# Timing of the slot-position evacuation for the first token tile in the last layer's grouped routing

A Trainium2 kernel in Tile, reviewed for correctness before it was run.

## The reference

~~~python
import math
import jax, jax.numpy as jnp
from jax import lax
import numpy as np
D_MODEL = 1024
BATCH = 1
SEQ = 256
DEPTH = 2
GRID_W = 64
CTX_LEN = 256
RMS_EPS = 1e-6
ROPE_BASE = 10000.0
N_MOD = 6
RET_HEADS = 4
RET_DK = 64
RET_DV = 128
RET_CHUNK = 128
CONV_WIDTH = 512
MLA_HEADS = 8
MLA_Q_RANK = 384
MLA_KV_RANK = 256
MLA_NOPE = 64
MLA_ROPE = 32
MLA_V = 64
ATTN_BLOCK = 128
N_BRANCH = 3
N_EXPERTS = 16
N_GROUPS = 4
EXPERTS_PER_GROUP = N_EXPERTS // N_GROUPS
TOP_K = 2
D_EXPERT = 512
IN_SIZES = (RET_HEADS * RET_DK, RET_HEADS * RET_DK, RET_HEADS * RET_DV, RET_HEADS * RET_DV,
            CONV_WIDTH, CONV_WIDTH, CONV_WIDTH, MLA_Q_RANK, MLA_KV_RANK, MLA_ROPE, N_BRANCH * D_MODEL)
IN_COLS = sum(IN_SIZES)
kernel_name = "hybrid_retention_conv_mla_moe_dit"
def split_cols(p):
    out = []
    off = 0
    for s in IN_SIZES:
        out.append(p[..., off:off + s])
        off += s
    return out
def rms_norm(x, w):
    xf = x.astype(jnp.float32)
    y = xf * lax.rsqrt(jnp.mean(xf * xf, axis=-1, keepdims=True) + RMS_EPS)
    return (y * w.astype(jnp.float32)).astype(x.dtype)
def rotary(x, pos):
    half = x.shape[-1] // 2
    inv = ROPE_BASE ** (-jnp.arange(half, dtype=jnp.float32) / half)
    ang = pos.astype(jnp.float32)[:, None] * inv[None, :]
    cos = jnp.cos(ang)[None, :, None, :]
    sin = jnp.sin(ang)[None, :, None, :]
    xf = x.astype(jnp.float32)
    x1, x2 = xf[..., :half], xf[..., half:]
    return jnp.concatenate([x1 * cos - x2 * sin, x2 * cos + x1 * sin], axis=-1).astype(x.dtype)
def axial_rotary(x, rows, cols):
    half = x.shape[-1] // 2
    return jnp.concatenate([rotary(x[..., :half], rows), rotary(x[..., half:], cols)], axis=-1)
def ret_split(p, dim, pos):
    b, l, _ = p.shape
    t = p.reshape(b, l, RET_HEADS, dim)
    if pos is not None:
        t = rotary(t, pos)
    return t.astype(jnp.float32)
def retention_chunked(q, k, v, log_g, s0, strict):
    b, l, h, dk = q.shape
    dv = v.shape[-1]
    n = l // RET_CHUNK
    qc = q.reshape(b, n, RET_CHUNK, h, dk)
    kc = k.reshape(b, n, RET_CHUNK, h, dk)
    vc = v.reshape(b, n, RET_CHUNK, h, dv)
    idx = jnp.arange(RET_CHUNK, dtype=jnp.float32)
    rel = idx[:, None] - idx[None, :]
    keep = (rel > 0) if strict else (rel >= 0)
    decay = jnp.where(keep[None], jnp.exp(log_g[:, None, None] * jnp.maximum(rel, 0.0)[None]), 0.0)
    scores = jnp.einsum('bnihd,bnjhd->bnhij', qc, kc) * decay[None, None]
    inner = jnp.einsum('bnhij,bnjhe->bnihe', scores, vc)
    zeta = jnp.exp(log_g[None, :] * (RET_CHUNK - 1 - idx)[:, None])
    u = jnp.einsum('bnjhd,bnjhe->nbhde', kc * zeta[None, None, :, :, None], vc)
    chunk_decay = jnp.exp(log_g * RET_CHUNK)[None, :, None, None]
    def step(s, u_n):
        return chunk_decay * s + u_n, s
    _, s_prev = lax.scan(step, s0, u)
    xi = jnp.exp(log_g[None, :] * (idx + 1.0)[:, None])
    cross = jnp.einsum('bnihd,nbhde->bnihe', qc * xi[None, None, :, :, None], s_prev)
    return (inner + cross).reshape(b, l, h, dv)
def ret_final_state(k, v, log_g, reverse):
    l = k.shape[1]
    pos = jnp.arange(l, dtype=jnp.float32)
    dist = pos if reverse else (l - 1.0 - pos)
    w = jnp.exp(dist[:, None] * log_g[None, :])
    return jnp.einsum('blhd,blhe->bhde', k * w[None, :, :, None], v)
def retention_bidir(q, k, v, log_gf, log_gb, s_f, s_b):
    y_f = retention_chunked(q, k, v, log_gf, s_f, False)
    y_b = retention_chunked(jnp.flip(q, 1), jnp.flip(k, 1), jnp.flip(v, 1), log_gb, s_b, True)
    return y_f + jnp.flip(y_b, 1)
def ret_output(y, pg, gn_w, w_o):
    b, l = y.shape[:2]
    yn = y * lax.rsqrt(jnp.mean(y * y, axis=-1, keepdims=True) + RMS_EPS)
    yn = yn.reshape(b, l, -1) * gn_w.astype(jnp.float32)
    return (jax.nn.silu(pg) * yn.astype(pg.dtype)) @ w_o
def short_conv(pb, pc, px, conv_w):
    u = pc * px
    up = jnp.pad(u, ((0, 0), (1, 1), (0, 0)))
    y = up[:, :-2] * conv_w[:, 0] + up[:, 1:-1] * conv_w[:, 1] + up[:, 2:] * conv_w[:, 2]
    return pb * y
def mla_queries(pq, q_norm, w_uq, rows, cols):
    b, l, _ = pq.shape
    q = (rms_norm(pq, q_norm) @ w_uq).reshape(b, l, MLA_HEADS, MLA_NOPE + MLA_ROPE)
    qn, qr = q[..., :MLA_NOPE], q[..., MLA_NOPE:]
    if rows is not None:
        qr = axial_rotary(qr, rows, cols)
    return qn, qr
def mla_keys(pkv, pkr, kv_norm, w_ukv, rows, cols):
    b, l, _ = pkv.shape
    kv = (rms_norm(pkv, kv_norm) @ w_ukv).reshape(b, l, MLA_HEADS, MLA_NOPE + MLA_V)
    kn, v = kv[..., :MLA_NOPE], kv[..., MLA_NOPE:]
    kr = pkr.reshape(b, l, 1, MLA_ROPE)
    if rows is not None:
        kr = axial_rotary(kr, rows, cols)
    return kn, kr, v
def mla_attend(qn, qr, kn, kr, v):
    scale = (MLA_NOPE + MLA_ROPE) ** -0.5
    s = jnp.einsum('bqhd,bkhd->bhqk', qn, kn) + jnp.einsum('bqhr,bkr->bhqk', qr, kr[:, :, 0])
    p = jax.nn.softmax(s.astype(jnp.float32) * scale, axis=-1).astype(v.dtype)
    o = jnp.einsum('bhqk,bkhd->bqhd', p, v)
    return o.reshape(o.shape[0], o.shape[1], -1)
def mla_attend_blocked(qn, qr, kn, kr, v):
    b, l = qn.shape[:2]
    nb = l // ATTN_BLOCK
    def to_blocks(t):
        return t.reshape(b, nb, ATTN_BLOCK, *t.shape[2:]).swapaxes(0, 1)
    out = lax.map(lambda qs: mla_attend(qs[0], qs[1], kn, kr, v), (to_blocks(qn), to_blocks(qr)))
    return out.swapaxes(0, 1).reshape(b, l, -1)
def merge_branches(pgate, y_ret, y_conv, y_mla, w_out):
    g = jax.nn.sigmoid(pgate.reshape(*pgate.shape[:-1], N_BRANCH, D_MODEL))
    m = g[..., 0, :] * y_ret + g[..., 1, :] * y_conv + g[..., 2, :] * y_mla
    return m @ w_out
def moe(h, w_router, router_bias, w1, w3, w2):
    shp = h.shape
    t = h.reshape(-1, shp[-1])
    scores = jax.nn.sigmoid((t @ w_router).astype(jnp.float32))
    biased = scores + router_bias.astype(jnp.float32)
    grp = biased.reshape(-1, N_GROUPS, EXPERTS_PER_GROUP)
    group_score = jnp.sum(lax.top_k(grp, TOP_K)[0], axis=-1)
    g_sel = jnp.argmax(group_score, axis=-1)
    in_grp = jnp.take_along_axis(grp, g_sel[:, None, None], axis=1)[:, 0]
    idx = g_sel[:, None] * EXPERTS_PER_GROUP + lax.top_k(in_grp, TOP_K)[1]
    w = jnp.take_along_axis(scores, idx, axis=1)
    w = w / jnp.sum(w, axis=-1, keepdims=True)
    gate = jnp.sum(jax.nn.one_hot(idx, N_EXPERTS, dtype=jnp.float32) * w[..., None], axis=1).astype(h.dtype)
    out = jnp.zeros_like(t)
    for e in range(N_EXPERTS):
        he = (jax.nn.silu(t @ w1[e]) * (t @ w3[e])) @ w2[e]
        out = out + gate[:, e:e + 1] * he
    return out.reshape(shp)
def trunk_layer(x, xc, silu_c, silu_cc, rows, cols, pos, w_ada, b_ada, norm1, norm2, w_in,
                ret_decay, ret_gn, w_ret_o, conv_w, w_conv_o, mla_q_norm, w_uq, mla_kv_norm,
                w_ukv, w_mla_o, w_out, w_router, router_bias, w1, w3, w2, update_ctx):
    mod_x = jnp.split((silu_c @ w_ada + b_ada)[:, None, :], N_MOD, axis=-1)
    mod_c = jnp.split((silu_cc @ w_ada + b_ada)[None, None, :], N_MOD, axis=-1)
    hx = rms_norm(x, norm1) * (1.0 + mod_x[1]) + mod_x[0]
    hc = rms_norm(xc, norm1) * (1.0 + mod_c[1]) + mod_c[0]
    px = split_cols(hx @ w_in)
    pc = split_cols(hc @ w_in)
    log_gf = jax.nn.log_sigmoid(ret_decay[0].astype(jnp.float32))
    log_gb = jax.nn.log_sigmoid(ret_decay[1].astype(jnp.float32))
    kc = ret_split(pc[1], RET_DK, None) * (RET_DK ** -0.5)
    vc = ret_split(pc[2], RET_DV, None)
    s_f = ret_final_state(kc, vc, log_gf, False)
    s_b = ret_final_state(kc, vc, log_gb, True)
    qx = ret_split(px[0], RET_DK, pos)
    kx = ret_split(px[1], RET_DK, pos) * (RET_DK ** -0.5)
    vx = ret_split(px[2], RET_DV, None)
    y_ret = ret_output(retention_bidir(qx, kx, vx, log_gf, log_gb, s_f, s_b), px[3], ret_gn, w_ret_o)
    y_conv = short_conv(px[4], px[5], px[6], conv_w) @ w_conv_o
    kn_c, kr_c, v_c = mla_keys(pc[8], pc[9], mla_kv_norm, w_ukv, None, None)
    kn_x, kr_x, v_x = mla_keys(px[8], px[9], mla_kv_norm, w_ukv, rows, cols)
    qn_x, qr_x = mla_queries(px[7], mla_q_norm, w_uq, rows, cols)
    kn = jnp.concatenate([kn_c, kn_x], axis=1)
    kr = jnp.concatenate([kr_c, kr_x], axis=1)
    v = jnp.concatenate([v_c, v_x], axis=1)
    y_mla = mla_attend_blocked(qn_x, qr_x, kn, kr, v) @ w_mla_o
    x_mid = x + mod_x[2] * merge_branches(px[10], y_ret, y_conv, y_mla, w_out)
    h2x = rms_norm(x_mid, norm2) * (1.0 + mod_x[4]) + mod_x[3]
    if update_ctx:
        zero = jnp.zeros_like(s_f)
        qc = ret_split(pc[0], RET_DK, None)
        yc_ret = ret_output(retention_bidir(qc, kc, vc, log_gf, log_gb, zero, zero), pc[3], ret_gn, w_ret_o)
        yc_conv = short_conv(pc[4], pc[5], pc[6], conv_w) @ w_conv_o
        qn_c, qr_c = mla_queries(pc[7], mla_q_norm, w_uq, None, None)
        yc_mla = mla_attend(qn_c, qr_c, kn_c, kr_c, v_c) @ w_mla_o
        xc_mid = xc + mod_c[2] * merge_branches(pc[10], yc_ret, yc_conv, yc_mla, w_out)
        h2c = rms_norm(xc_mid, norm2) * (1.0 + mod_c[4]) + mod_c[3]
        n_ctx = xc.shape[1]
        f = moe(jnp.concatenate([h2c, h2x], axis=1), w_router, router_bias, w1, w3, w2)
        return x_mid + mod_x[5] * f[:, n_ctx:], xc_mid + mod_c[5] * f[:, :n_ctx]
    return x_mid + mod_x[5] * moe(h2x, w_router, router_bias, w1, w3, w2), xc
def setup_inputs(seed: int = 0) -> dict:
    key = jax.random.key(seed)
    ks = jax.random.split(key, 32)
    f32 = jnp.float32
    def nrm(k, shape, scale):
        return jax.random.normal(k, shape, f32) * scale
    base_decay = jnp.log(2.0 ** (5.0 + jnp.arange(RET_HEADS, dtype=f32)) - 1.0)
    return {
        'x': nrm(ks[0], (BATCH, SEQ, D_MODEL), 1.0),
        'c': nrm(ks[1], (BATCH, D_MODEL), 1.0),
        'ctx': nrm(ks[2], (BATCH, CTX_LEN, D_MODEL), 1.0),
        'c_ctx': nrm(ks[3], (D_MODEL,), 1.0),
        'w_ada': nrm(ks[4], (DEPTH, D_MODEL, N_MOD * D_MODEL), 0.5 * D_MODEL ** -0.5),
        'b_ada': nrm(ks[5], (DEPTH, N_MOD * D_MODEL), 0.02),
        'norm1': 1.0 + nrm(ks[6], (DEPTH, D_MODEL), 0.05),
        'norm2': 1.0 + nrm(ks[7], (DEPTH, D_MODEL), 0.05),
        'w_in': nrm(ks[8], (DEPTH, D_MODEL, IN_COLS), D_MODEL ** -0.5),
        'ret_decay': base_decay[None, None, :] + nrm(ks[9], (DEPTH, 2, RET_HEADS), 0.1),
        'ret_gn': 1.0 + nrm(ks[10], (DEPTH, RET_HEADS * RET_DV), 0.05),
        'w_ret_o': nrm(ks[11], (DEPTH, RET_HEADS * RET_DV, D_MODEL), (RET_HEADS * RET_DV) ** -0.5),
        'conv_w': nrm(ks[12], (DEPTH, CONV_WIDTH, 3), 3.0 ** -0.5),
        'w_conv_o': nrm(ks[13], (DEPTH, CONV_WIDTH, D_MODEL), CONV_WIDTH ** -0.5),
        'mla_q_norm': 1.0 + nrm(ks[14], (DEPTH, MLA_Q_RANK), 0.05),
        'w_uq': nrm(ks[15], (DEPTH, MLA_Q_RANK, MLA_HEADS * (MLA_NOPE + MLA_ROPE)), MLA_Q_RANK ** -0.5),
        'mla_kv_norm': 1.0 + nrm(ks[16], (DEPTH, MLA_KV_RANK), 0.05),
        'w_ukv': nrm(ks[17], (DEPTH, MLA_KV_RANK, MLA_HEADS * (MLA_NOPE + MLA_V)), MLA_KV_RANK ** -0.5),
        'w_mla_o': nrm(ks[18], (DEPTH, MLA_HEADS * MLA_V, D_MODEL), (MLA_HEADS * MLA_V) ** -0.5),
        'w_out': nrm(ks[19], (DEPTH, D_MODEL, D_MODEL), D_MODEL ** -0.5),
        'w_router': nrm(ks[20], (D_MODEL, N_EXPERTS), D_MODEL ** -0.5),
        'router_bias': nrm(ks[21], (N_EXPERTS,), 0.01),
        'w1': nrm(ks[22], (DEPTH, N_EXPERTS, D_MODEL, D_EXPERT), D_MODEL ** -0.5),
        'w3': nrm(ks[23], (DEPTH, N_EXPERTS, D_MODEL, D_EXPERT), D_MODEL ** -0.5),
        'w2': nrm(ks[24], (DEPTH, N_EXPERTS, D_EXPERT, D_MODEL), D_EXPERT ** -0.5),
        'final_norm': 1.0 + nrm(ks[25], (D_MODEL,), 0.05),
    }
def reference(x, c, ctx, c_ctx, w_ada, b_ada, norm1, norm2, w_in, ret_decay, ret_gn, w_ret_o,
              conv_w, w_conv_o, mla_q_norm, w_uq, mla_kv_norm, w_ukv, w_mla_o, w_out,
              w_router, router_bias, w1, w3, w2, final_norm):
    n_tok = x.shape[1]
    n_rows = n_tok // GRID_W
    pos = jnp.arange(n_tok, dtype=jnp.int32)
    rows = jnp.repeat(jnp.arange(n_rows, dtype=jnp.int32), GRID_W)
    cols = pos - rows * GRID_W
    silu_c = jax.nn.silu(c)
    silu_cc = jax.nn.silu(c_ctx)
    xc = ctx
    for l in range(DEPTH):
        x, xc = trunk_layer(x, xc, silu_c, silu_cc, rows, cols, pos, w_ada[l], b_ada[l], norm1[l], norm2[l],
                            w_in[l], ret_decay[l], ret_gn[l], w_ret_o[l], conv_w[l], w_conv_o[l],
                            mla_q_norm[l], w_uq[l], mla_kv_norm[l], w_ukv[l], w_mla_o[l], w_out[l],
                            w_router, router_bias, w1[l], w3[l], w2[l], l < DEPTH - 1)
    return rms_norm(x, final_norm)
_drawn_inputs = setup_inputs
def setup_inputs(seed=0):
    import zlib
    import numpy as np
    out = dict(_drawn_inputs(seed))
    spreads = {}
    factors = {'ret_gn': 3.972, 'mla_q_norm': 8.0, 'mla_kv_norm': 4.624}
    for name, (base, spread) in spreads.items():
        noise = np.random.default_rng([zlib.crc32(name.encode()), seed]).standard_normal(out[name].shape)
        drawn = base * np.exp(spread * noise) if base else spread * noise
        out[name] = __import__('jax').numpy.asarray(drawn.astype(out[name].dtype))
    for name, factor in factors.items():
        out[name] = (out[name] * factor).astype(out[name].dtype)
    return out
~~~

## The kernel before

This version deadlocked:

~~~text
DeadlockException: Deadlock detected!
Tile eraw_2391_12052 (needed by I-12053, InstDMACopy from kernel.py::913) is waiting for a slot of tag 'eraw' of pool 'me1' (bufs=5); all of that tag's slots are held by eraw_2213_11195, eraw_2214_11197, eraw_2215_11199, eraw_2216_11201, eraw_2217_11203.
Tile eraw_2407_12113 (needed by I-12114, InstDMACopy from kernel.py::913) is waiting for a slot of tag 'eraw2' of pool 'mg1' (bufs=6); all of that tag's slots are held by eraw_2272_11559, eraw_2273_11561, eraw_2274_11563, eraw_2275_11565, eraw_2276_11567, eraw_2277_11569.
Tile eraw_2435_12218 (needed by I-12219, InstDMACopy from kernel.py::913) is waiting for a slot of tag 'mr41' of pool 'me1' (bufs=1); all of that tag's slots are held by eraw_2353_11902.
Tile mr_2499_12480 (needed by I-12481, InstDMACopy from kernel.py::248) is waiting for a slot of tag 'mr21' of pool 'me1' (bufs=1); all of that tag's slots are held by ohr_11825.
Tile fn_2500_12482 (needed by I-12483, InstDMACopy from kernel.py::1709) is waiting for a slot of tag 'fn' of pool 'mf1' (bufs=1); all of that tag's slots are held by fn_2355_11910.
Tile eraw_2440_12232 (needed by I-12233, InstDMACopy from kernel.py::913) is waiting for a slot of tag 'mr31' of pool 'me1' (bufs=1); all of that tag's slots are held by eraw_2354_11904.
[cut]
~~~

Parts that the change does not touch are left out, as marked.

~~~python
import math
from contextlib import ExitStack, nullcontext
import numpy as np
import concourse.bass as bass
import concourse.tile as tile
from concourse import mybir
from concourse._compat import with_exitstack
F32 = mybir.dt.float32
F32R = mybir.dt.float32r
F16 = mybir.dt.float16
I32 = mybir.dt.int32
AF = mybir.ActivationFunctionType
ALU = mybir.AluOpType
AX = mybir.AxisListType
P = 128
D = 1024
KD = D // P
L = 256
NTOK = 2 * L
GRID_W = 64
DEPTH = 2
NE = 16
NG = 4
DE = 512
CAP = 112
LAST = 3
FLAG = 10
MID = 1
AHEAD = (8, 18)
LA = 2
ND = (1, 0)
FOR = (160, 192)
REST = (152, 24)
NEH = 4
EPS = 1e-6
MLA_H = 8
MLA_SCALE = (64 + 32) ** -0.5
C_Q, C_K, C_V, C_PG, C_PB, C_PC, C_PX = 0, 256, 512, 1024, 1536, 2048, 2560
C_PQ, C_PKV, C_PKR, C_GATE = 3072, 3456, 3712, 3744
_CW = [("ident", 128), ("perm_r", 128), ("perm_m", 128), ("ones", 128), ("cos_r", 256), ("sin_r", 256),
       ("cos_m", 256), ("sin_m", 256), ("delta", 384),
       ("tri", 128), ("iota", 128), ("iota512", 512), ("tokid", 4), ("ew", 16), ("gw", 4), ("ecap", 16), ("low", 16), ("e1", 16)]
_CO = {}
# ... lines 44 to 47 left out
CWIDTH = _off
C_MOE = _CO["tri"][0]
# ... lines 50 to 92 left out
def tile_hybrid(ctx, tc, x, c, ctxt, c_ctx, w_ada, b_ada, norm1, norm2, w_in, ret_decay, ret_gn, w_ret_o,
# ... lines 94 to 96 left out
    PS = bass.MemoryType.PSUM
    V, A, G, TE = nc.vector, nc.scalar, nc.gpsimd, nc.tensor
    def pool(name, side="left", space=None):
# ... lines 100 to 104 left out
        return tc.tile_pool(**kw)
# ... lines 106 to 110 left out
    def small(tag, shape, bufs=2, dt=F32):
        return base.tile(shape, dt, name=nm(tag), tag="s_" + tag, bufs=bufs)
    cst = base.tile([P, C_MOE], F32, name="cst")
# ... lines 114 to 118 left out
    cols = base.tile([P, 18], F32, name="cols")
    convc = base.tile([P, 3, 8], F32, name="convc")
    sC = base.tile([P, KD, 32], F32, name="sC")
    lg = base.tile([P, 16], F32, name="lg")
    wr = base.tile([P, KD, NE], F32, name="wr")
    rb = base.tile([P, NE], F32, name="rb")
    mfeat = base.tile([P, DEPTH, 2, KD, 2], F32, name="mfeat")
# ... lines 126 to 177 left out
    ROW_SCALE = rstd_scale(D)
# ... lines 179 to 184 left out
    class Ada:
# ... lines 186 to 205 left out
        def load(self, k):
            l, b = self.l, self.b
            w = self.pool.tile([P, 2048], F32, name=nm("adaw"), tag="adaw", bufs=self.bufs)
            self.loaded[k] = nc.sync.dma_start(w, w_ada[l, k * P:(k + 1) * P, b * 2048:(b + 1) * 2048]).ins
            self.w[k] = w
        def step(self, k):
# ... lines 212 to 214 left out
            if k == 0:
                self.ps = psa.tile([P, 512], F32, name=nm("psa"), tag="psa")
# ... lines 217 to 245 left out
    def mod_row(pl, l, n, s, tag, bufs, queue=nc.sync):
        t = pl.tile([P, D], F32, name=nm("mr"), tag=tag, bufs=bufs)
# ... lines 248 to 261 left out
    for l in range(DEPTH):
        T0 = 0 if l == 0 else 2
        NTT = 4 - T0
        q0 = T0 * P
        NQ = NTOK - q0
        streams = [(0, 0, L), (1, L, L)] if l == 0 else [(1, 0, L)]
        NS = len(streams)
# ... lines 269 to 277 left out
        def ps_tile():
            return pp.tile([P, 512], F32, name=nm("ps"), tag="ps", bufs=7)
        NT2 = 5 if l == 0 else 6
        def t2():
            return mx.tile([P, 512], F32, name=nm("t2"), tag="t2", bufs=NT2)
        NRAW, NHL = (3, 3) if l == 0 else (4, 3)
        if l == 0:
            for tg in ("whi", "wlo"):
                mx.tile([P, 1024], F32R, name=nm("first"), tag=tg, bufs=NHL)
        else:
            mx.tile([P, 1024], F32, name=nm("first"), tag="wraw", bufs=NRAW)
        def load(src, kt, n, heads=None, alt=None, behind=None, hi_behind=None):
            raw = wr_.tile([P, 1024], F32, name=nm("wraw"), tag="wraw", bufs=NRAW)
            if alt is None:
                hi = mx.tile([P, 1024], F32R, name=nm("whi"), tag="whi", bufs=NHL)
                lo = mx.tile([P, 1024], F32R, name=nm("wlo"), tag="wlo", bufs=NHL)
# ... lines 294 to 311 left out
            else:
                c_, cut = heads
                H = n // c_
# ... lines 315 to 332 left out
        hh = hx.tile([P, KD, NTOK], F32R, name=f"hh{l}", tag="hh")
        hl = hx.tile([P, KD, NTOK], F32R, name=f"hl{l}", tag="hl")
# ... lines 335 to 346 left out
        if l == 0:
            xin = base.tile([P, 4, D], F32, name="xin", tag="resid")
            xT = base.tile([P, KD, 2 * L], F32, name="xT", tag="zz")
            cr = ma.tile([16, P], F32, name="cr", tag="cr")
            rows = ma.tile([18, P], F32, name="rows")
            convr = ma.tile([8, 384], F32, name="convr")
# ... lines 353 to 369 left out
            zrow = ma.tile([8, P], F32, name="zrow")
# ... lines 371 to 391 left out
            for t in range(4):
                sq = ma.tile([P, D], F32, name=nm("sq"), tag="sq")
# ... lines 394 to 457 left out
        else:
            def norm1_g(s):
                xn = ma.tile([P, 2, D], F32, name=nm("xn"), tag="qT")
                with ExitStack() as behind:
# ... lines 462 to 464 left out
                    for t in range(2):
                        if s == 1:
                            rs = rs1[:, t:t + 1]
                        else:
                            sq = ma.tile([P, D], F32, name=nm("sq"), tag="kt")
# ... lines 470 to 480 left out
            for tg, n, b in (("pe", 512, 3), ("sc", 4 * L, 2), ("vv", 2048, 1), ("u", 516, 1), ("bh", 1536, 1)):
                ma.tile([P, n], F32, name=nm("first"), tag=tg, bufs=b)
# ... lines 483 to 521 left out
        def merge_g(br, w_o, yh, yl):
            wp = None
            for o in range(KD):
# ... lines 525 to 534 left out
                if br == 1:
                    mT.append(mx.tile([P, NQ], F32, name=nm("mT"), tag="mT", bufs=KD))
                    V.scalar_tensor_tensor(mT[o], th[:, :NQ], 1.0, ps[:, :NQ], op0=ALU.add, op1=ALU.mult)
                else:
# ... lines 539 to 541 left out
                    else:
                        V.tensor_tensor(th[:, :NQ], mT[o], th[:, :NQ], op=ALU.add)
                        mh.append(mx.tile([P, NQ], F32R, name=nm("mh"), tag="mT", bufs=KD))
# ... lines 545 to 548 left out
        T_MERGE = 8 * 36 * 0.42 * NQ
        if l == 0:
            def branch_tile(name, tag):
                t = base.tile([P, 2, 4, NQ], F32R, name=f"{name}{l}", tag=tag)
                return t[:, 0], t[:, 1]
        else:
            bt = []
            def branch_tile(name, tag):
                if not bt:
                    bt.append(base.tile([P, 2, 2, 4, NQ], F32R, name="bt", tag="zz"))
# ... lines 559 to 561 left out
        for j in range(4):
# ... lines 563 to 568 left out
            u = ma.tile([P, 2, L + 2], F32, name=nm("u"), tag="u")
# ... lines 570 to 583 left out
            if l > 0 and j == 0:
# ... lines 585 to 587 left out
                for t in range(2):
                    parts.append(ma.tile([P, D], F32, name=nm("f"), tag=("vv", "bh")[t]))
# ... lines 590 to 601 left out
        if l == 0:
            ztab = ma.tile([CAP, 2 * NE], F32, name="ztab")
# ... lines 604 to 608 left out
        qT = ma.tile([P, 2, NTOK], F32, name=f"rq{l}", tag="bh")
        kT = ma.tile([P, 2, NTOK], F32, name=f"rk{l}", tag="bl")
# ... lines 611 to 629 left out
        vr = ma.tile([P, 4, 512], F32, name=f"vr{l}", tag="vv")
# ... lines 631 to 648 left out
        def decay_tables(h):
            E = ma.tile([P, 2, 2, 384], F32, name=nm("E"), tag="kt")
# ... lines 651 to 662 left out
        def retention_g():
            Eh = None
            st = {}
            rsb = ma.tile([P, 4, 512], F32, name="rsb", tag="qT")
# ... lines 667 to 689 left out
            for h in range(4):
# ... lines 691 to 693 left out
                av = ma.tile([P, 512], F32, name=nm("av"), tag="pe", bufs=3)
# ... lines 695 to 697 left out
                for s, c0, w in streams:
                    kts = [0, 1] if s == 0 else [0, 1, 2, 3]
                    st[h, s] = ma.tile([P, 4, L], F32, name=nm("sc"), tag="sc", bufs=2)
# ... lines 701 to 721 left out
        def feat_norm(pss, t0, gcol):
# ... lines 723 to 728 left out
            rs, r1, r2 = (ma.tile([P, 512], F32, name=nm("rs"), tag="pe", bufs=3) for _ in range(3))
            rstd_of(rs[:, :w], gps[:, :w], n * P, r1[:, :w], r2[:, :w], act=True)
            th_ = ma.tile([P, n, 512], F32R, name=nm("bh"), tag="bh")
            tl_ = ma.tile([P, n, 512], F32R, name=nm("bl"), tag="bl")
# ... lines 733 to 738 left out
        def mla_projections_g():
# ... lines 740 to 744 left out
            QT = ma.tile([96, MLA_H, NQ], F32, name=f"QT{l}", tag="qT")
            ps = yield from proj_g(C_PKR, n=32, t0=0)
            kr = ma.tile([32, NTOK], F32, name=nm("kr"), tag="u")
            rot(kr, ps, NTOK, cos_m, sin_m, "perm_m", 32)
            yield 430
            wa, wb = (ma.tile([P, 2, 1024], F32R, name=nm("wq"), tag=tg) for tg in ("kt", "vv"))
            alts = [(wa[:, 0, :], wa[:, 1, :]), (wb[:, 0, :], wb[:, 1, :]),
                    [ma.tile([P, 1024], F32R, name=nm("wq"), tag="sc", bufs=2) for _ in range(2)]]
# ... lines 753 to 772 left out
            vm = ma.tile([P, 4, 512], F32, name=f"vm{l}", tag="vv")
# ... lines 774 to 777 left out
        T_RET = 4 * (24 * 0.42 * NQ + NS * 3 * 850 + 900)
        T_MLP = 3 * 24 * 0.42 * NQ + 3 * 24 * 216 + 54 * 0.42 * NQ + 4000
        interleave(mixers_g(), T_RET + T_MLP, merge_g(1, w_conv_o, ych, ycl), T_MERGE)
        QT, kr, kvh, kvl, vm = (mla[n] for n in ("QT", "kr", "kvh", "kvl", "vm"))
        def keys_values(h):
            wk = load(w_ukv[l, :, h * 128:(h + 4) * 128], 2, 512, (128, 64))
            K_ = ma.tile([96, 4, NTOK], F32, name=nm("KT"), tag="kt")
# ... lines 785 to 804 left out
        def attention_g():
# ... lines 806 to 808 left out
            KT = None
            def probs(u):
# ... lines 811 to 818 left out
                pe = ma.tile([P, 512], F32, name=nm("pe"), tag="pe", bufs=3)
# ... lines 820 to 824 left out
            def turn(u):
# ... lines 826 to 828 left out
                if qt == 0 and h % 2 == 0:
                    if s == 0:
                        st["PT", s] = ma.tile([P, 2, 2, L], F32, name=nm("PT"), tag="sc", bufs=2)
                    else:
                        st["PT", s] = mx.tile([P, 2, 4, L], F32, name=nm("PT"), tag="adaw", bufs=l + 1)
# ... lines 834 to 840 left out
            def output(j, s, c0):
                nk = 2 if s == 0 else 4
                PT = st.pop(("done", j, s))
# ... lines 844 to 856 left out
            KT = yield from keys_values(0)
            for i in range(n + LA + 1):
                if i < n:
                    u = units[i]
                    if u[0] == 4 and u[1] == streams[0][0] and u[3] == 0:
                        KT = yield from keys_values(4)
# ... lines 863 to 880 left out
        cmoe[0] = me.tile([P, CWIDTH - C_MOE], F32, name=nm("cmoe"), tag="cmoe")
# ... lines 882 to 884 left out
        NA, NB = (7, 6) if l == 0 else (5, 6)
# ... lines 886 to 889 left out
        for e in range(NE):
            pieces += [(w1[l, e, 256 * i:256 * i + 256, :], 2) for i in range(4)]
            ups = [(w3[l, e, 256 * i:256 * i + 256, :], 2) for i in range(4)]
            downs = [(w2[l, e - 1, P * i:P * i + P, :], 1) for i in range(4)] if e > 0 else []
            pieces += downs + ups if e < NE - 1 else ups + downs
        pieces += [(w2[l, NE - 1, :, 256 * i:256 * i + 256], 4) for i in range(4)]
        raws = {}
        loaded = [0]
        used = [0]
        latest = {}
        held = []
        scored, routed = [], []
        free, slot = [], {}
        def offer(n, alloc, upto=1000):
            free.extend([(alloc, upto)] * n)
        def prefetch(queue=nc.sync, most=1000):
            while free and loaded[0] < len(pieces) and most:
                alloc, upto = free.pop(0)
                if loaded[0] >= upto:
                    continue
                p = loaded[0]
                src, kt = pieces[p]
                raw = alloc()
                latest["load"] = queue.dma_start(raw.rearrange("p (k n) -> p k n", k=kt),
                                                 src.rearrange("(k p) n -> p k n", p=P)).ins
                raws[p], slot[p] = raw, (alloc, upto)
                loaded[0] += 1
                most -= 1
        def queued(ins):
            return tc.issue_after(ins) if ins is not None else nullcontext()
        def raw_piece():
            i = used[0]
            used[0] += 1
            free.append(slot[i])
            return raws.pop(i)
        def weights(after=(None, None)):
            i = used[0]
            used[0] += 1
            raw, kt = raws.pop(i), pieces[i][1]
            hi = me2.tile([P, 1024], F32R, name=nm("ehi"), tag="ehi", bufs=NEH)
            lo = me2.tile([P, 1024], F32R, name=nm("elo"), tag="elo", bufs=NEH)
            if i < n_ada + 8:
                after = scored[-1], held[0] if held else routed[0]
            elif len(held) > 1 and held[1] is not None:
                after, held[1] = (None, held[1]), None
            with queued(after[0]):
                latest["hi"] = A.copy(hi, raw).ins
            with queued(after[1]):
                latest["lo"] = V.tensor_tensor(lo, raw, hi.bitcast(F32), op=ALU.subtract).ins
            free.append(slot[i])
            prefetch()
            return [t.rearrange("p (k n) -> p k n", k=kt) for t in (hi, lo)]
        if l == 0:
            late_rows = [lambda: et("gg", [P, 8 * cap], F32R, 2)[:, :512].bitcast(F32), lambda: et("late", [P, 512])]
            late_ada = Ada(1, 2, None, 0, None, lambda: late_rows.pop()())
            def late_steps(ks, after):
                with tc.issue_after(after):
                    for kk in ks:
                        late_ada.w[kk] = [raw_piece() for _ in range(2)]
                        late_ada.step(kk)
                prefetch()
        merging = merge_g(2, w_mla_o, oh, ol)
        for _ in range(6):
            next(merging)
        for n in (2, 4, 3):
            for s, _, _ in streams:
                mrow[n, s] = mod_row(me, l, n, s, f"mr{n}{s}", 1)
        offer(NA, lambda: me.tile([P, 1024], F32, name=nm("eraw"), tag="eraw", bufs=NA))
        prefetch()
        run(merging)
        fill(100)
        stH.close()
        mg = stM.enter_context(pool(f"mg{l}", side="right"))
        offer(NB, lambda: mg.tile([P, 1024], F32, name=nm("eraw"), tag="eraw2", bufs=NB))
        prefetch()
        if l == 0:
            resid = base.tile([P, 4, D], F32, name="resid", tag="resid")
            nc.sync.dma_start(resid[:, 0:2, :], ctxt[0].rearrange("(t p) d -> p t d", p=P))
            nc.sync.dma_start(resid[:, 2:4, :], x[0].rearrange("(t p) d -> p t d", p=P))
        else:
            h2h = me.tile([P, 2, D], F32R, name="h2h", tag="h2h")
            h2l = me.tile([P, 2, D], F32R, name="h2l", tag="h2l")
        h2 = {}
        wo_alt = mx.tile([P, 2, 1024], F32R, name=f"woalt{l}", tag="adaw", bufs=l + 1)
        def update(ps, t, cs):
            T = T0 + t
            tmp = t2()
            V.tensor_tensor(tmp, ps, mrow[2, T // 2][:, cs], op=ALU.mult)
            V.tensor_tensor(resid[:, T, cs], resid[:, T, cs], tmp, op=ALU.add)
            if l == 1:
                if t not in h2:
                    h2[t] = mg.tile([P, D], F32, name=nm("h2"), tag=("xe", "xe2")[t])
                V.tensor_tensor(h2[t][:, cs], resid[:, T, cs], mrow[4, T // 2][:, cs], op=ALU.mult)
        def norm2_rows(t):
            T = T0 + t
            hr = h2[t]
            if l == 0:
                V.tensor_tensor(hr, resid[:, T, :], mrow[4, T // 2], op=ALU.mult)
            with queued(og_ins[t] if l == 1 else None):
                V.scalar_tensor_tensor(hr, hr, rstd2[t], mrow[3, T // 2], op0=ALU.mult, op1=ALU.add)
                if l == 1 and t == 0:
                    A.copy(h2h[:, t, :], hr)
            h2w.append(nc.gpsimd.dma_start(h2d[t * P:(t + 1) * P, :], hr).ins)
        rows34 = me.tile([32, P], F32, name=nm("rows34"), tag="rows34")
        for n in (3, 4):
            for s, _, _ in streams:
                r = 16 * (n - 3) + 8 * s
                nc.sync.dma_start(rows34[r:r + 8, :], modd[l][s, n * D:(n + 1) * D].rearrange("(k p) -> k p", p=P))
        ps34 = ps_tile()
        TE.transpose(ps34[:, :32], rows34, ident[:32, :32])
        cols34 = me.tile([P, 2, 2, KD], F32, name=nm("cols34"), tag="cols34")
        V.tensor_copy(cols34.rearrange("p a s k -> p (a s k)"), ps34[:, :32])
        wrs, lc = {}, {}
        for s, _, _ in streams:
            w3_, wrs[s] = (me.tile([P, KD, NE], F32, name=nm("wrs"), tag="wrs", bufs=2 * NS) for _ in range(2))
            for dst, a in ((w3_, 0), (wrs[s], 1)):
                V.tensor_tensor(dst, wr, cols34[:, a, s, :].unsqueeze(2).to_broadcast([P, KD, NE]), op=ALU.mult)
            for k in range(KD):
                TE.matmul(ps34[:, 32 + NE * s:32 + NE * s + NE], C("ones"), w3_[:, k, :], start=(k == 0), stop=(k == KD - 1))
            lc[s] = me.tile([P, NE], F32, name=nm("lc"), tag="lc", bufs=NS)
            V.tensor_copy(lc[s], ps34[:, 32 + NE * s:32 + NE * s + NE])
        ssq2 = small("ssq2", [P, NTT, 2], 1)
        lps = [None]
        h2w, og_ins = [], []
        rstd2, hTs = {}, {}
        def features(t, half):
            T = T0 + t
            cs = slice(half * 512, half * 512 + 512)
            if half == 0 and l == 0:
                h2[t] = mg.tile([P, D], F32, name=nm("h2"), tag=("xe", "xe2")[t % 2])
            tp = ps_tile()
            for j in range(4):
                TE.transpose(tp[:, j * P:(j + 1) * P], resid[:, T, half * 512 + j * P:half * 512 + (j + 1) * P], ident)
            hT = t2()
            A.copy(hT, tp)
            hTs[t, half] = hT
            A.activation(tp, resid[:, T, cs], AF.Square, accum_out=ssq2[:, t, half:half + 1])
        def logits_part(t, half):
            for k in range(4 * half, 4 * half + 4):
                latest["logits"] = TE.matmul(lps[0][:, t * NE:(t + 1) * NE], hTs[t, half][:, k % 4 * P:(k % 4 + 1) * P],
                                             wrs[(T0 + t) // 2][:, k, :], start=(k == 0), stop=(k == KD - 1)).ins
        def logits(t):
            ss = small("ss", [P, 4])
            V.tensor_tensor(ss[:, 0:1], ssq2[:, t, 0:1], ssq2[:, t, 1:2], op=ALU.add)
            rstd_of(ss[:, 1:2], ss[:, 0:1], D, ss[:, 2:3], ss[:, 3:4])
            rstd2[t] = ss[:, 1:2]
            lt = small("lt", [P, NE])
            scaled_ = V.scalar_tensor_tensor(lt, lps[0][:, t * NE:(t + 1) * NE], ss[:, 1:2], lc[(T0 + t) // 2],
                                             op0=ALU.mult, op1=ALU.add).ins
            if l == 1 and t == 1:
                with queued(scaled_):
                    V.tensor_tensor(h2l[:, 0, :], h2[0], h2h[:, 0, :].bitcast(F32), op=ALU.subtract)
            select(t, lt)
        def positions(sel, cum, n, dst):
            pps = ps_tile()[:, :sel.shape[1] * n]
            TE.matmul(pps, C("ones"), cum, start=True, stop=False)
            TE.matmul(pps, C("tri"), sel, start=False, stop=True)
            flat = "p t e -> p (t e)"
            posn, keep, posm = (d.rearrange(flat) for d in dst)
            V.scalar_tensor_tensor(posm, pps, 1.0, sel.rearrange(flat), op0=ALU.add, op1=ALU.mult)
            def rest():
                V.scalar_tensor_tensor(keep, pps, float(cap), sel.rearrange(flat), op0=ALU.is_lt, op1=ALU.mult)
                A.copy(posn, pps)
            return rest
        if l == 1:
            posn, keep, posm = slots_ = [small(tg, [P, NTT, NG], 1) for tg in ("posn", "keep", "posm")]
            oh = []
            kept = []
            def group_slots(t):
                if t == 0:
                    oh.append(me.tile([P, NTT, NG, P], F32R, name="ohr", tag="mr21"))
                ts = slice(t, t + 1)
                kept.append(positions(og[:, ts, :], cumg[:, ts, :], NG, [d[:, ts, :] for d in slots_]))
                for g in range(NG):
                    ins = V.tensor_scalar(oh[0][:, t, g, :], C("iota"), posm[:, t, g:g + 1], None, op0=ALU.is_equal)
                return ins.ins
        chosen = []
        tz, o1, o2, sel, cum = (small(n, [P, NTT, NE], 1) for n in ("tz", "o1", "o2", "sel", "cum"))
        og, cumg = (small(n, [P, NTT, NG], 1) for n in ("og", "cumg"))
        rbh = small("rbh", [P, NE], 1)
        V.tensor_scalar(rbh, rb, 0.5, None, op0=ALU.add)
        V.memset(cum[:, 0, :], 0.0)
        V.memset(cumg[:, 0, :], 0.0)
        def select(t, lt):
            scored.append(A.activation(tz[:, t, :], lt, AF.Tanh, scale=0.5).ins)
            bi = small("bi", [P, NE])
            V.scalar_tensor_tensor(bi, tz[:, t, :], 0.5, rbh, op0=ALU.mult, op1=ALU.add)
            b4 = bi.rearrange("p (g e) -> p g e", g=NG)
            def group():
                pr = small("pr", [P, NG, 6])
                V.tensor_tensor(pr[:, :, 0:3], b4[:, :, 0:3], b4[:, :, 1:4], op=ALU.add)
                V.tensor_tensor(pr[:, :, 3:5], b4[:, :, 0:2], b4[:, :, 2:4], op=ALU.add)
                V.tensor_tensor(pr[:, :, 5:6], b4[:, :, 0:1], b4[:, :, 3:4], op=ALU.add)
                yield
                gs = small("gs", [P, NG])
                V.tensor_reduce(gs, pr, axis=AX.X, op=ALU.max)
                yield
                m = small("m", [P, 1], 4)
                V.tensor_reduce(m, gs, axis=AX.X, op=ALU.max)
                yield
                V.scalar_tensor_tensor(gs, gs, m, C("gw"), op0=ALU.is_equal, op1=ALU.mult)
                yield
                m = small("m", [P, 1], 4)
                V.tensor_reduce(m, gs, axis=AX.X, op=ALU.max)
                yield
                og_ins.append(V.tensor_scalar(og[:, t, :], gs, m, None, op0=ALU.is_equal).ins)
            def experts():
                v = b4
                for o_ in (o1, o2):
                    o4 = o_[:, t, :].rearrange("p (g e) -> p g e", g=NG)
                    m = small("m4", [P, NG], 4)
                    V.tensor_reduce(m, v, axis=AX.X, op=ALU.max)
                    yield
                    e_ = small("e4", [P, NG, 4])
                    V.tensor_tensor(e_, v, m.unsqueeze(2).to_broadcast([P, NG, 4]), op=ALU.is_equal)
                    yield
                    V.tensor_tensor(e_, e_, C("gw").unsqueeze(1).to_broadcast([P, NG, 4]), op=ALU.mult)
                    yield
                    m = small("m4", [P, NG], 4)
                    V.tensor_reduce(m, e_, axis=AX.X, op=ALU.max)
                    yield
                    V.tensor_tensor(o4, e_, m.unsqueeze(2).to_broadcast([P, NG, 4]), op=ALU.is_equal)
                    yield
                    if o_ is o1:
                        v = small("bj", [P, NG, 4])
                        V.scalar_tensor_tensor(v, o4, -2e30, b4, op0=ALU.mult, op1=ALU.add)
                        yield
            def finish():
                for o_ in (o1, o2):
                    o4 = o_[:, t, :].rearrange("p (g e) -> p g e", g=NG)
                    V.tensor_tensor(o4, o4, og[:, t, :].unsqueeze(2).to_broadcast([P, NG, 4]), op=ALU.mult)
                V.tensor_tensor(sel[:, t, :], o1[:, t, :], o2[:, t, :], op=ALU.add)
            if l == 1:
                run(group())
                chosen.extend([experts, finish])
                if t == 0:
                    V.tensor_copy(cumg[:, 1, :], og[:, 0, :])
                    group_slots(0)
                return
            both = [group(), experts()]
            while both:
                for g in list(both):
                    if next(g, both) is both:
                        both.remove(g)
            finish()
            if t + 1 < NTT:
                V.tensor_tensor(cum[:, t + 1, :], cum[:, t, :], sel[:, t, :], op=ALU.add)
        vps = [ps_tile() for _ in range(NTT)]
        for kk in range(4):
            wp = load(w_out[l, 2 * kk * P:(2 * kk + 2) * P, 0:512], 2, 512)
            for t in range(NTT):
                for k2 in range(2):
                    k = 2 * kk + k2
                    tt = slice(t * P, (t + 1) * P)
                    mm3(vps[t], (mh[k][:, tt], ml[k // 4][:, k % 4, tt]), (wp[0][:, k2, :], wp[1][:, k2, :]),
                        k == 0, k == KD - 1)
        for t in range(NTT):
            update(vps[t], t, slice(0, 512))
        wps = [load(w_out[l, 2 * kk * P:(2 * kk + 2) * P, 512:1024], 2, 512,
                    alt=(wo_alt[:, 0, :], wo_alt[:, 1, :]) if kk == 3 else None) for kk in range(4)]
        if l == 0:
            offer(3, lambda: wr_.tile([P, 1024], F32, name=nm("wraw"), tag="wraw", bufs=NRAW), REST[l] + n_ada)
            prefetch()
        lps[0] = ps_tile()
        for t in range(NTT):
            ps = ps_tile()
            for k in range(KD):
                tt = slice(t * P, (t + 1) * P)
                mm3(ps, (mh[k][:, tt], ml[k // 4][:, k % 4, tt]),
                    (wps[k // 2][0][:, k % 2, :], wps[k // 2][1][:, k % 2, :]), k == 0, k == KD - 1)
                if k == 1:
                    features(t, 0)
                if t and k == 3:
                    features(t - 1, 1)
                if t and k == 5:
                    logits_part(t - 1, 1)
                    logits(t - 1)
                    norm2_rows(t - 1)
                    if t - 1 == 1:
                        for tg in ("mr20", "mr40", "mr30"):
                            offer(1, lambda tg=tg: me.tile([P, 1024], F32, name=nm("eraw"), tag=tg), 1000 if tg == "mr30" else REST[l] + n_ada)
                        prefetch()
            update(ps, t, slice(512, 1024))
            logits_part(t, 0)
        features(t, 1)
        logits_part(t, 1)
        logits(t)
        norm2_rows(t)
        zz = base.tile([P, 4, 1024], F32, name=nm("raws"), tag="zz")
        stP.close()
        stB.close()
        me2 = stM.enter_context(pool(f"mf{l}"))
        pp = stM.enter_context(pool(f"pm{l}", space=PS))
        def ps_tile():
            return pp.tile([P, 512], F32, name=nm("ps"), tag="ps", bufs=5)
        def ytiles(thirds=False):
            py = [pp.tile([P, 512], F32, name=nm("py"), tag="py", bufs=2) for _ in range(2)]
            if not thirds:
                return [(py[0], slice(0, 512)), (py[1], slice(512, 1024))]
            last_ = psa.tile([P, 512], F32, name=nm("psa"), tag="psa")
            return [(py[0], slice(0, 512)), (py[1][:, :256], slice(512, 768)), (last_[:, :256], slice(768, 1024))]
        def et(tag, shape, dt=F32, bufs=1):
            return me2.tile(shape, dt, name=nm(tag), tag=tag, bufs=bufs)
        def sm(tag, *shape, dt=F32):
            return et(tag, [P, NTT] + list(shape), dt)
        def bc(ap, n):
            return ap.unsqueeze(len(ap.shape)).to_broadcast(list(ap.shape) + [n])
        def row(name, n):
            return C(name).unsqueeze(1).to_broadcast([P, NTT, n])
        if l == 0:
            for tg in ("ehi", "elo"):
                et(tg, [P, 1024], F32, NEH)
        else:
            for tg in ("mr41", "mr31"):
                offer(1, lambda tg=tg: me.tile([P, 1024], F32, name=nm("eraw"), tag=tg))
        for i in range(4):
            offer(1, lambda i=i: zz[:, i, :], FOR[l] + n_ada)
        if l == 0:
            offer(ND[l], lambda: et("eraw3", [P, 1024], F32, ND[l]))
            offer(1, lambda: et("fx", [P, 1024]), REST[l] + n_ada)
            prefetch(most=6)
            with queued(h2w[-1]):
                prefetch(nc.gpsimd, 2)
        else:
            offer(1, lambda: et("fn", [P, 1024]), REST[l] + n_ada)
            prefetch()
        sc_, oge = sm("sc_", NE), sm("oge", NE)
        w1_, w2_ = sm("w1_"), sm("w2_")
        def token_gates():
            V.tensor_scalar(sc_, tz, 0.5, 0.5, op0=ALU.mult, op1=ALU.add)
            for ww, oo in ((w1_, o1), (w2_, o2)):
                V.tensor_tensor(oge, oo, sc_, op=ALU.mult)
                V.tensor_reduce(ww, oge, axis=AX.X, op=ALU.add)
            den = sm("den")
            V.tensor_tensor(den, w1_, w2_, op=ALU.add)
            V.reciprocal(den, den)
            V.tensor_tensor(w1_, w1_, den, op=ALU.mult)
            V.tensor_tensor(w2_, w2_, den, op=ALU.mult)
        def up(x, between=None, at=MID):
            ps = ps_tile()
            for kk in range(4):
                if kk == at and between is not None:
                    between()
                wp = weights()
                latest["mm"] = mm6([(ps[:cap, :], (x[0][:, k, :], x[1][:, k, :]), (wp[0][:, k % 2, :], wp[1][:, k % 2, :]),
                      k == 0, k == KD - 1) for k in (2 * kk, 2 * kk + 1)])
                follow()
            return ps
# ... lines 1238 to 1250 left out
        def turn_g(th):
# ... lines 1252 to 1256 left out
            else:
                gg = mg.tile([P, 1024], F32R, name=nm("gg"), tag=("xe", "xe2")[gg_no[0] % 2])
# ... lines 1259 to 1351 left out
        def beyond(flag, gov):
            with tc.If(flag > 0):
                if l == 0:
                    hr, xT = (mg.tile([P, D], F32, name=nm("hr"), tag="eraw2", bufs=NB) for _ in range(2))
                    raw, tt, m5c = (me.tile([P, D], F32, name=nm("raw"), tag="eraw", bufs=NA) for _ in range(3))
                    nc.scalar.dma_start(m5c, modd[l][0, 5 * D:6 * D].partition_broadcast(P))
                else:
                    f1, f2 = (me.tile([P, 2, D], F32, name=nm("f"), tag=tg) for tg in ("h2h", "h2l"))
# ... lines 1360 to 1362 left out
                with tc.For_i(0, NE) as e:
                    for t in range(NTT):
                        T = T0 + t
# ... lines 1366 to 1406 left out
        if l == 0:
            posn, keep, posm = slots_ = [sm(tg, NE) for tg in ("posn", "keep", "posm")]
            kept = positions(sel, cum, NE, slots_)
            tok16 = et("tok16", [P, 4], F16)
            V.tensor_copy(tok16, C("tokid"))
# ... lines 1412 to 1457 left out
            def fetch(e, early=False):
# ... lines 1459 to 1468 left out
                xe = mg.tile([P, D], F32, name=nm("xe"), tag="xe2" if e == 1 else "xe")
# ... lines 1470 to 1472 left out
            def turn_x(e):
                xe = xes.pop(e)
                xh = me.tile([P, KD, cap], F32R, name=nm("xh"), tag="mr41")
                xl = me.tile([P, KD, cap], F32R, name=nm("xl"), tag="mr31")
# ... lines 1477 to 1489 left out
            def scaled(e, yps):
                if e < NE - LAST:
                    ys = me.tile([P, 2, 512], F32, name=nm("ys"), tag="mr21")
                    return keep_rows(e, yps, ys)
                if not ygs:
                    yg = base.tile([P, 2, 2, D], F32R, name="yg", tag="zz")
# ... lines 1496 to 1516 left out
            def collect(t):
                got[t] = mg.tile([P, D], F32, name=nm("f"), tag="xe2") if t == 2 else et("fx", [P, D])
# ... lines 1519 to 1524 left out
            with queued(routed[0]):
                held.append(V.tensor_copy(gone[1], gone[0]).ins)
            kept()
            with tc.issue_after(fetch(1, True)):
                prefetch(nc.gpsimd)
# ... lines 1530 to 1535 left out
            for e in range(NE):
# ... lines 1537 to 1562 left out
                if e == 0:
                    offer(1, lambda: mg.tile([P, 1024], F32, name=nm("eraw"), tag="xe2"), REST[l] + n_ada)
# ... lines 1565 to 1590 left out
                if e > NE - LAST:
                    keep_rows(e - 1, yps, (mg.tile([P, 2, 512], F32, name=nm("ys"), tag="xe") if e < NE - 1 else
                                           mg.tile([P, 2, 512], F32, name=nm("ys"), tag="eraw2", bufs=NB)))
# ... lines 1594 to 1603 left out
            ys = mg.tile([P, D], F32, name=nm("ys"), tag="eraw2", bufs=NB)
# ... lines 1605 to 1607 left out
        else:
# ... lines 1609 to 1611 left out
            with queued(ins):
                scored.append(A.copy(h2h[:, 1, :], h2[1]).ins)
                V.tensor_tensor(h2l[:, 1, :], h2[1], h2h[:, 1, :].bitcast(F32), op=ALU.subtract)
                while chosen:
                    run(chosen.pop(0)())
                    chosen.pop(0)()
                for f in kept:
                    f()
                token_gates()
# ... lines 1621 to 1627 left out
            xps.append(psa.tile([P, 512], F32, name=nm("psa"), tag="psa"))
# ... lines 1629 to 1638 left out
            rows_by_slots([KD - 1])
            gsl = et("gsl", [P, NG, NE + 1])
            def slot_gates():
                gp = ps_tile()[:, :NG * (NE + 1)].rearrange("p (g n) -> p g n", g=NG)
                for g in range(NG):
                    for t in range(NTT):
                        TE.matmul(gp[:, g, :], oh[:, t, g, :].bitcast(F32), gt[:, t, :],
                                  start=(t == 0), stop=(t == NTT - 1))
                V.tensor_copy(gsl, gp)
                ov, ci = overflow(og, keep, NG)
                gov = sm("gov", NE)
                V.tensor_tensor(gov.rearrange("p t (g e) -> p t g e", g=NG),
                                gt[:, :, :NE].rearrange("p t (g e) -> p t g e", g=NG), bc(ov, 4), op=ALU.mult)
                return ci, gov
            cur = [None]
            ygs = {}
            def finish(e, between=None, ready=None):
                i = e % 4
                if i == 0:
                    cur[0] = ytiles(e // 4 == NG - 1)
                last = i == 3
                down(cur[0], i == 0, last, between, ready)
                if last:
                    yps = cur[0]
                    yg = ygs[e // 4] = me.tile([P, 2, D], F32R, name=nm("yg"), tag=("h2h", "h2l")[e // 4 % 2])
# ... lines 1664 to 1714 left out
            wps = [weights(ggs[0][2]) for _ in range(4)]
            oT = slots(NG - 1)
            yg = me.tile([P, 2, D], F32R, name=nm("yg"), tag="h2l")
            rf = me.tile([P, 2, D], F32, name="rf", tag="h2h")
# ... lines 1719 to 1736 left out
_INS = ['x', 'c', 'ctx', 'c_ctx', 'w_ada', 'b_ada', 'norm1', 'norm2', 'w_in', 'ret_decay', 'ret_gn', 'w_ret_o',
        'conv_w', 'w_conv_o', 'mla_q_norm', 'w_uq', 'mla_kv_norm', 'w_ukv', 'w_mla_o', 'w_out',
        'w_router', 'router_bias', 'w1', 'w3', 'w2', 'final_norm']
_OUTS = [((1, 256, 1024), 'float32')]
def kernel(**inputs):
# ... lines 1742 to 1745 left out
    for name in _INS + ["consts"]:
        a = _consts() if name == "consts" else np.ascontiguousarray(inputs[name])
        arrays[f"in_{name}_dram"] = a
        args.append(nc.dram_tensor(f"in_{name}_dram", a.shape, mybir.dt.from_np(a.dtype), kind="ExternalInput").ap())
    for i, (shape, dtype) in enumerate(_OUTS):
        args.append(nc.dram_tensor(f"out_{i}_dram", shape, mybir.dt.from_np(np.dtype(dtype)),
# ... lines 1752 to 1757 left out
~~~

## The change

The last layer routes its two token tiles by group, and the first tile's slot positions and one-hot matrix are built early, while the second tile's output projection is still running. `positions` leaves two operations in a returned closure, the `keep` mask and the copy of the raw positions, so that they stay off the critical path. The change runs that closure at once for tile 0 and keeps the deferral for tile 1. Tile 0's PSUM tile is then finished with before the mixer's PSUM pool is closed and the expert phase opens its own.

~~~diff
--- before.py
+++ after.py
@@ -1058,11 +1058,15 @@
             def group_slots(t):
                 if t == 0:
                     oh.append(me.tile([P, NTT, NG, P], F32R, name="ohr", tag="mr21"))
                 ts = slice(t, t + 1)
-                kept.append(positions(og[:, ts, :], cumg[:, ts, :], NG, [d[:, ts, :] for d in slots_]))
+                rest = positions(og[:, ts, :], cumg[:, ts, :], NG, [d[:, ts, :] for d in slots_])
                 for g in range(NG):
                     ins = V.tensor_scalar(oh[0][:, t, g, :], C("iota"), posm[:, t, g:g + 1], None, op0=ALU.is_equal)
+                if t == 0:
+                    rest()
+                else:
+                    kept.append(rest)
                 return ins.ins
         chosen = []
         tz, o1, o2, sel, cum = (small(n, [P, NTT, NE], 1) for n in ("tz", "o1", "o2", "sel", "cum"))
         og, cumg = (small(n, [P, NTT, NG], 1) for n in ("og", "cumg"))
~~~

## The check

The check is the build for the chip, then a run in the instruction-level simulator with its race detector on. The run must end, and the outputs must be finite and agree with the reference within bounds. The ways it can end:

A. it passes
B. a data race: two accesses to the same memory (SBUF, PSUM or DRAM) that nothing orders, a PSUM bank conflict among them
C. a semaphore race: a wait that different increments can meet, or an increment or clear that is not ordered with a wait and can change what the wait sees
D. deadlock or hang: instructions wait on each other for ever, whether the build finds the cycle, the simulator stops, or the run times out
E. NaN or inf turns up in an output or on the way
F. wrong values: finite, but they differ from the reference by more than the check allows
G. a read of memory that was never written or still holds another tile's data, or an access out of bounds
H. the build refuses the kernel: no space, an operand or instruction that the hardware rules do not allow, or a check of the builder such as low-precision accumulation
I. the chip stops the program with an error

## The review, before the run

**What held the old version.** `group_slots(0)` runs inside `logits(0)`, so its `pps` comes from the mixer's PSUM pool (`tag="ps", bufs=7`). The closure reading that tile ran only at `for f in kept: f()`, after `stP.close()` and after pool `pm1` was opened.

That loop stands under `with queued(ins)`. `ins` appears to be the last one-hot write of `group_slots(1)`; the lines that set it are omitted. That write needs `posm`, which needs tile 1's `pps`, which by then comes from `pm1`.

`pm1` takes 5 `ps` plus 2 `py` banks, the same 7 the mixer pool had, with `psa` in the remaining bank. So `pm1` waits for tile 0's `pps`, that waits for its `keep` operation, that waits for `ins`, and `ins` waits for `pm1`.

**The message agrees.** `mr41` and `mr31` were already given to `eraw` tiles, so `norm2_rows(1)` and the updates had been scheduled. `mr21` was held by `ohr`, so tile 0's one-hot had its slot. `fn` was held, so SBUF pool `mf1` was usable. The first five `eraw` loads were never consumed, which fits `weights()` waiting behind the routing block.

**After the change.** For t = 0 both readers of `pps` in the closure are issued with no edge to `ins`. The VectorE `keep` needs `pps` and `og[:, 0]`; the ScalarE copy needs `pps`. `og[:, 0]` comes from `group()`, run to its end just before. The other mixer PSUM tiles (`ps34`, `vps`, `lps[0]`, `ps`, `tp`) have their last reader before `stP.close()`. `kept` now holds only tile 1's closure, whose `pps` belongs to `pm1`.

**One-hot slot.** `ohr` shares `mr21` (bufs=1) with `mrow[2, 1]`, which `update(ps, 1, slice(512, 1024))` still reads later in the code. The one-hot write must wait for that update. The update needs `ps`, `t2()`, `resid` and `h2[1]`, none of which depends on `ohr`. Other ready work may pass the waiting write, and the old message shows `ohr` receiving the slot. `rest()` follows those writes in the code but reads nothing of `ohr`.

**PSUM order in the mixer pool.** The next `ps` tile after `pps` is the transpose target of `features(1, 1)`. The first write of `pps` needs only the zeroed `cumg[:, 0]`, so it cannot hold that up in a circle. Live tiles there are about `lps`, `ps`, `tp` and `pps`, against 7 slots. The change only shortens the life of `pps`.

**Values.** `keep[:, 0]` and `posn[:, 0]` get the same inputs as before; `finish` reads `og` and does not change it. The slices passed as `dst` bind tile 0's columns. Tile 1's closure writes `[:, 1]`, so both columns are written before `overflow(og, keep, NG)`.

**Accumulation.** `pps` has its own bank, with `start=True` and then `start=False`. In `lps`, tile 1's first matmul clears the bank's written-bits only after tile 0's group has ended. As the Trainium skill's "PSUM — Partial Sum Buffer" states, this clears bits and not data, so tile 0's logits survive.

**Small tiles.** `bi` has 2 buffers for two tiles, and both are held until the deferred `experts` run. `m` has 4 for four uses. `posn`, `keep` and `posm` are allocated once.

**Layer 0.** It never calls `group_slots`, and its `kept()` reads a tile of the pool that is still open.

**Least trust.** The hand-over at `stP.close()` into `pm1`, followed by the `queued(ins)` block, deserves the least trust. A second edge in the omitted lines could still close a cycle. The expert phase of layer 1 also could not run in the old version, so a later fault there may have been hidden.

Chances: A 80%, B 2%, C 1%, D 9%, E 1%, F 3%, G 2%, H 1%, I 1%.

Forecast: A.

## The result

The version passed the check. It also gave the right result on a Trainium2 chip.

## Why

**What decides it.** The two versions differ in one thing. For tile 0 the closure returned by `positions` now runs at once, instead of joining `kept`. The earlier version stopped with a deadlock at build; this one passes. So the late run of tile 0's closure was a necessary part of the cycle.

**The likely cycle, in code order.**
- The holder comes first. `group_slots(0)`, called in `logits(0)`, takes `pps` from the mixer's PSUM pool (`tag="ps", bufs=7`).
- Next comes `stP.close()`, and `pp = stM.enter_context(pool(f"pm{l}", space=PS))` opens a pool of 5 `ps` and 2 `py` banks.
- The waiter comes after that. `positions` looks up `ps_tile` when it is called, so a later `group_slots(1)` takes its `pps` from the new pool.
- Last in code came the holder's final reads, in `for f in kept: f()` under `with queued(ins)`.

If `ins` is the last one-hot write of `group_slots(1)`, tile 0's VectorE `keep` write had to follow it. That write needs `posm`, so it needs the new bank, and the new bank waited for the old one. The ScalarE copy `A.copy(posn, pps)` runs on another engine than `ins` and got no such edge; `keep` alone was enough.

**Why it holds now.** For t = 0 both readers of `pps` in the closure are issued inside `group_slots(0)`, ahead of `stP.close()` in code and with no edge to `ins`. They need only `pps` and `og[:, 0, :]`, and `run(group())` has already produced `og[:, 0, :]`. `kept` holds tile 1's closure alone, and its `pps` belongs to the pool then open.

**The one-hot slot.** `ohr` reuses `mr21`, held before it by `mrow[2, 1]`. In code order `ohr` asks for the slot in `logits(0)`, at `k == 5` of t = 1. The holder's last reader, `update(ps, t, slice(512, 1024))` for t = 1, comes later. So the one-hot writes must wait for that update. It needs nothing from `ohr`, so there is no circle. The earlier message already shows `mr21` held by `ohr_11825`, so this hand-over worked even then. The two operations of `rest()` do not read `ohr`, so that wait need not hold `pps`.

**Values.** `keep[:, 0]` and `posn[:, 0]` have the same inputs as before, because `finish` reads `og` and never writes it. Tile 1's closure fills column 1 before `overflow(og, keep, NG)` reads `keep`.

**Slips that would break it (not run).** Writing `rest` without the call would leave column 0 of `keep` and `posn` unwritten, and `overflow` is handed `keep`. Putting the `keep` write of `rest()` under an edge to a VectorE instruction that needs the new pool, such as tile 1's last one-hot write, would be expected to restore the wait.

**What is not settled.** The printed deadlock list is cut and names no PSUM tile; its lines show later waits for SBUF slots, four of them by weight loads, one by a modulation row and one by an `fn` tile. The lines that set `ins`, the call of `group_slots(1)`, and the lines that open the mixer's PSUM pool are omitted. Whether every `pm1` tile waited or only the one on tile 0's bank is not shown.

## On a chip

This version gave the right result on a Trainium2 chip, so the chip is not in doubt for that run. The Trainium skill's page "PSUM — Partial Sum Buffer" says that two engines touching one bank and quadrant at once raise an error and can spoil data. The chip run shows no such harm in its own timing, and the check's race detector, which also looks for PSUM bank conflicts, let the version pass.

## The review in hindsight

The forecast was right. The deciding step was to follow tile 0's `pps` from its pool to its last reader: "that waits for its `keep` operation, that waits for `ins`, and `ins` waits for `pm1`". It then checked that after the change both readers in the closure are "issued with no edge to `ins`". The version's pass bears out that the late closure was the part to move.

The check of `mr21` was also useful. It saw that the holder's last reader lies later in code than `ohr`, and used the earlier message to show that the slot had been handed over.

One statement is firmer than its support. "So `pm1` waits for tile 0's `pps`" is given flatly, yet the printed part of the message names no PSUM tile and the pool's opening lines are omitted. The review marked its doubt about `ins` but not about this. The 9% left for a second cycle was reasonable, since the one earlier build shown did not get through the expert phase of layer 1.

## What to carry to other kernels

When a function hands back a closure to be run later, list the tiles that the closure reads and the pool each came from. If that pool closes before the closure runs, check whether the closure's instructions wait on anything that needs the pool opened in its place. The printed part of a deadlock message may show only the slots queued behind the stall, so work back to the instruction that should have freed them.
